# A change to a kernel

A Trainium2 kernel in raw Bass. Each change is traced through the code before it is run; then its result is given, and at the end why.

## The inputs

From the reference program:

~~~python
D_MODEL = 1024
BATCH = 1
SEQ = 256
DEPTH = 1
CHUNK = 64
EPS = 1e-6
A_HEADS = 8
A_DK = 128
A_DV = 128
A_QK = A_HEADS * A_DK
A_V = A_HEADS * A_DV
CONV_W = 4
CONV_CH = 2 * A_QK + A_V
B_HEADS = 8
B_DK = 128
B_DV = 128
B_K = B_HEADS * B_DK
B_V = B_HEADS * B_DV
IN_SPLITS = (A_QK, A_QK, A_V, A_HEADS, A_HEADS, A_V, B_K, B_V, B_K, B_V, D_MODEL, D_MODEL)
IN_WIDTH = 3 * A_QK + 2 * A_V + 2 * A_HEADS + 2 * B_K + 2 * B_V + 2 * D_MODEL
N_KEYS = 128
N_EXPERTS = N_KEYS * N_KEYS
P_HEADS = 8
P_DKEY = 256
P_DHALF = P_DKEY // 2
P_TOPK = 16
P_TOKEN_BLOCK = 128
DEPTH_2 = 2
N_MIXERS = 2
N_POOL_LAYERS = (DEPTH_2 + 1) // 2
N_ATTN_LAYERS = DEPTH_2 // 2
ALPHA = (2.0 * DEPTH_2) ** 0.25
BETA = (8.0 * DEPTH_2) ** -0.25
LN_EPS = 1e-5
POOL_WINDOWS = (2, 4, 8, 16)
N_GROUPS = len(POOL_WINDOWS)
GROUP_W = D_MODEL // N_GROUPS
HEAD_DIM = 64
N_HEADS = D_MODEL // (2 * HEAD_DIM)
V_DIM = 2 * HEAD_DIM
D_ATTN = N_HEADS * V_DIM
Q_BLOCK = 128
NUM_BUCKETS = 32
def setup_inputs(seed=0):
    out = dict(first_inputs(seed))
    for name, value in second_inputs(seed + 1).items():
        if name != "x":
            out[name + "_2"] = value
    return out
def setup_inputs(seed=0):
    import zlib
    import numpy as np
    out = dict(_drawn_inputs(seed))
    spreads = {}
    factors = {'a_onorm': 3.794,
     'b_lower_bound': 4.545,
     'b_onorm': 3.921,
     'final_norm': 2.739,
     'pool_scale_2': 8.0,
     'subln_g_2': 8.0}
    for name, (base, spread) in spreads.items():
        noise = np.random.default_rng([zlib.crc32(name.encode()), seed]).standard_normal(out[name].shape)
        drawn = base * np.exp(spread * noise) if base else spread * noise
        out[name] = jnp.asarray(drawn.astype(out[name].dtype))
    for name, factor in factors.items():
        out[name] = (out[name] * factor).astype(out[name].dtype)
    return out
~~~

## The kernel

This version passes the check below. Parts that the changes do not touch are left out, as marked.

~~~python
from contextlib import ExitStack
import numpy as np
import concourse.bass as bass
from concourse import mybir
F32 = mybir.dt.float32
I32 = mybir.dt.int32
U32 = mybir.dt.uint32
ALU = mybir.AluOpType
ACT = mybir.ActivationFunctionType
AX_X = mybir.AxisListType.X
P = 128
D = 1024
T = 256
TILES = T // P
# ... lines 15 to 51 left out
PLAN += WEIGHTS[[x for x, _ in WEIGHTS].index("ff0"):]
# ... lines 53 to 87 left out
    groups = [((s <= t) & (s > t - w)) / np.minimum(t + 1, w) - (s == t) for w in WINDOWS]
    m = np.stack(groups, 1).astype(np.float32)
    return np.ascontiguousarray(m.reshape(TILES, P, len(WINDOWS), T).transpose(1, 0, 2, 3))
def rel_bucket(n):
    large = 16 + (np.log(np.maximum(n, 1) / 16) / np.log(8.0) * 16).astype(np.int64)
    return np.where(n < 16, n, np.minimum(large, 31))
PARTS = 10
GATE_A, Q_A, K_A, V_A, F_B, I_B, Q_B, GATE_B, MIX_A, MIX_B = range(PARTS)
SCRATCH = TILES * PARTS * D
STATE_A, STATE_B, KEPT_IN = 12, 13, 14
KEPT = SCRATCH + D * KEPT_IN
NORM_G, NORM_B = SCRATCH + 10 * D, SCRATCH + 11 * D
# ... lines 100 to 106 stand in the diff
class Signal:
    def __init__(self, ctx, nc, name):
        self.sem = ctx.enter_context(nc.semaphore(name))
        self.base = 0
    def count(self, n):
        return self.sem, self.base + n
class Chain:
    def __init__(self, ctx, nc, name):
        self.sem = ctx.enter_context(nc.semaphore(name))
        self.n, self.turn = 0, 0
    def next(self):
        self.n += 1
        return self.sem
    def made(self, behind=0):
        return self.sem, self.turn + (self.n - behind)
# ... lines 122 to 143 left out
class Core:
    def __init__(self, nc, ctx, dram):
# ... lines 146 to 152 left out
        self.main = self.sb("main", [P, MAIN])
        self.small = self.sb("small", [P, 768])
# ... lines 155 to 169 left out
        self.x_loaded = sig("x_loaded")
# ... lines 171 to 186 left out
        self.dve_chain = Chain(ctx, nc, "dve_chain")
# ... lines 188 to 191 left out
    def next(self, name):
        if name not in self.named:
            self.named[name] = Signal(self.ctx, self.nc, name)
        self.raised[name] = self.raised.get(name, 0) + 1
        return self.named[name].sem
    def count(self, name, n=1):
        if name not in self.named:
            self.named[name] = Signal(self.ctx, self.nc, name)
        return self.named[name].count(n)
# ... lines 201 to 204 left out
    def up(self, name):
        self.risen[name] = self.risen.get(name, 0) + 1
        return self.flag(name)
    def at(self, name, m=0, n=1):
        return self.flag(name), PER_TILE.get(name, 1) * m + n
# ... lines 210 to 217 left out
        for at, row in ((NORM_G, f"ln_{name[:-1]}_g{name[-1]}"), (NORM_B, f"ln_{name[:-1]}_b{name[-1]}")):
# ... lines 219 to 236 left out
        at = WALL_AT[first:first + max(n, 0)]
# ... lines 238 to 383 left out
def read_turned_tile(c, act, dst, nth):
    for n in (0, 2):
        act.wait_ge(*c.turned.count(2 * nth + n // 2 + 1))
# ... lines 387 to 391 left out
def read_turned(c, eng, dst, nth):
    for n in range(4):
        eng.wait_ge(*c.turned.count(4 * nth + n + 1))
# ... lines 395 to 399 left out
def rms_norm(c, first=False):
    nc = c.nc
    g, squared = c.area(NORM_G, D), c.area(10 * D, TILES, D)
    out = c.area(6 * D, TILES, D) if first else c.x
    row_in = c.ahead_loaded.base
    stat = c.small[:, 0:16]
    squares, variance, root, scale = (stat[:, 2 * n:2 * n + 2] for n in range(4))
    loads = 16 * 4 if first else 0
    with nc.Block() as block:
        @block.sync
        def _(sp):
            if first:
                for m in range(TILES):
                    sp.dma_start(c.x[:, m, :], c.dram["x"][m]).then_inc(c.x_loaded.sem, 16)
                sp.dma_start(g, c.dram["norm1"]).then_inc(c.loaded.sem, 16)
                sp.dma_start(c.mat("ident"), c.dram["mats"][:, MAT["ident"], :]).then_inc(c.loaded.sem, 16)
                sp.dma_start(c.w_conv[:, :, :], c.dram["w_conv"]).then_inc(c.loaded.sem, 16)
                sp.dma_start(c.w_bt[:, :, :], c.dram["w_bt"]).then_inc(c.loaded.sem, 16)
                for n in range(2):
                    sp.dma_start(c.panels[:, n, :], c.dram["wall"][n]).then_inc(c.panel_loaded[n].sem, 16)
            else:
                for dst, src in ((c.area(POOL_AT, TILES * len(WINDOWS), T),
                                  c.dram["pool_m"].rearrange("p m g t -> p (m g) t")),
                                 (c.area(POOL_AT + 8 * T, 2 * len(WINDOWS), 2 * P),
                                  c.dram["pool_w"].rearrange("p g k n -> p (g k) n")),
                                 (c.area(POOL_AT + 8 * T + 16 * P, D), c.dram["rows"][ROW["pool_scale"]])):
                    sp.dma_start(dst, src).then_inc(c.pool_loaded.sem, 16)
        @block.scalar
        def _(act):
            if first:
                for n in range(4):
                    act.sem_inc(c.bank_read[n].sem, 1)
# ... lines 432 to 451 stand in the diff
                dve.wait_ge(c.ahead_loaded.sem, row_in)
# ... lines 453 to 458 stand in the diff
                pe.wait_ge(*c.loaded.count(loads))
                for m in range(TILES):
                    pe.wait_ge(*c.count("normed", m + 1))
                turn(c, pe, out)
    c.loaded.base += loads
    if first:
        c.turned.base += 4
    c.end_stage()
class Project:
    def __init__(self, c):
        self.raw = c.area(SCRATCH, 3 * HEADS, T + 4)
        self.main = c.main[:, 0:SCRATCH].rearrange("p (m n t) -> p m n t", m=TILES, t=P)
        self.bt = c.ps[:, 4, 0:32]
def project_sync(c, sp):
    for dst, src in ((c.mats[:, 1:, :], c.dram["mats"][:, 1:, :]), (c.masks[:, :, :], c.dram["masks"]),
                     (c.onorm[:, :, :], c.dram["onorms"]), (c.small[:, A_LOG:A_LOG + 8], c.dram["a_log"]),
                     (c.small[:, A_LOG + 8:A_LOG + 16], c.dram["dt_bias"]),
                     (c.small[:, IOTA:IOTA + TOPK], c.dram["iota"]),
# ... lines 477 to 480 left out
def project_tensor(c, pe):
# ... lines 482 to 488 left out
    pe.wait_ge(*c.consts_loaded.count(16 * 8))
def project_scalar(c, act):
    t = Project(c)
    act.wait_ge(*c.at("zeros"))
    def silu(n):
        act.wait_ge(*c.at("conv", 0, n + 1))
        x = t.main[:, :, HEADS * (Q_A + n):HEADS * (Q_A + n + 1), :]
        act.activation(x, x, ACT.Silu).then_inc(c.act_chain.next(), 1)
# ... lines 497 to 511 left out
    act.wait_ge(*c.act_chain.made())
    act.wait_ge(*c.consts_loaded.count(16 * 8))
def project_vector(c, dve):
    t = Project(c)
    dve.memset(t.raw[:, :, 0:3], 0.0).then_inc(c.up("zeros"), 1)
    for q in range(COUNT["conv"]):
        for j in range(2):
# ... lines 519 to 521 left out
            for tap in range(CONV_W):
                for k in range(2):
# ... lines 524 to 528 left out
                    else:
                        dve.wait_ge(*c.dve_chain.made(behind=1))
                        ins = dve.scalar_tensor_tensor(out=out, in0=src, scalar=w, in1=out,
                                                       op0=ALU.mult, op1=ALU.add)
                    ins.then_inc(c.dve_chain.next(), 1)
        if q % 2:
            dve.wait_ge(*c.dve_chain.made())
            dve.memset(c.small[:, 700:701], 0.0).then_inc(c.up("conv"), 1)
    dve.wait_ge(*c.consts_loaded.count(16 * 8))
    dve.wait_ge(*c.at("bt"))
class Units:
    def __init__(self, c, names):
        self.c, self.names = c, list(names)
        self.at = {x: i for i, x in enumerate(self.names)}
# ... lines 543 to 549 left out
    def emptied(self, name):
        assert self.names[self.n] == name, (name, self.names[self.n])
        u = self.at[name]
        return self.c.pair_read[u % 2].count(u // 2)
# ... lines 554 to 556 left out
    def full(self, name):
        u = self.at[name]
        return self.c.pair_full[u % 2].count(u // 2 + 1)
    def freed(self, name):
        return self.c.pair_read[self.at[name] % 2].sem
    def read_out(self, name):
        u = self.at[name]
        return self.c.pair_read[u % 2].count(u // 2 + 1)
    def close(self):
        n = len(self.names)
        assert self.n == n, (self.n, n)
        for p in range(2):
            self.c.pair_full[p].base += (n + 1 - p) // 2
# ... lines 570 to 577 stand in the diff
        dve.wait_ge(*c.dve_chain.made())
    dve.wait_ge(*c.at(f"{of}_squares", m))
    step(dve.tensor_reduce(stat[:, 0:8], squared, AX_X, ALU.add))
    dve.tensor_scalar(stat[:, 8:16], stat[:, 0:8], 1.0 / DH, EPS, ALU.mult, ALU.add)\
       .then_inc(c.up(f"{of}_mean"), 1)
# ... lines 583 to 589 stand in the diff
DIAG_RING = 8
BEHIND = 3
UV = 2 * D
PANELS_FROM = 12
PANELS_UNTIL = 56
PARTS_FROM = 76
CHOICE_FREE = 40
DELTA_FREE = 6
GROUPS = ((0, 1), (1, 1), (2, 2), (4, 2), (6, 2))
CHOICE_PANELS, CHOICE_SCORES = {1: (1,), 2: (2, 3)}, {1: 2, 2: 3, 3: 4}
GROUP_AT = {first * TOPK: g for g, (first, _) in enumerate(GROUPS)}
class Experts:
# ... lines 602 to 628 left out
        self.buf_of, self.before, self.turn = [], [], []
# ... lines 630 to 676 left out
    def dot(self, dve, r):
# ... lines 678 to 680 left out
        dve.scalar_tensor_tensor(out=u, in0=u, scalar=1.0, in1=self.c.row(m, H2), op0=ALU.mult, op1=ALU.mult,
                                 accum_out=self.dots_at[:, m, q:q + 1]).then_inc(self.dotted, 1)
# ... lines 683 to 705 left out
    def weigh(self, act, first):
# ... lines 707 to 711 left out
        for k in range(GROUP):
            act.activation(self.weights[:, m, q + k:q + k + 1], self.gates[:, m, q + k:q + k + 1], ACT.Copy,
                           scale=self.dots_at[:, m, q + k:q + k + 1]).then_inc(self.weight_made, 1)
        for k in range(GROUP):
# ... lines 716 to 721 left out
            act.activation(self.diags[self.of_pe(r) % DIAG_RING], self.c.mat("ident"), ACT.Copy,
                           scale=self.weights[:, m, q + k:q + k + 1]).then_inc(self.diag_made, 1)
# ... lines 724 to 740 left out
def finish_vector(c, dve):
    rows = c.experts
    for m in range(TILES):
# ... lines 744 to 746 left out
        dve.tensor_tensor(x, x, rows.y(m), ALU.add).then_inc(c.dve_chain.next(), 1)
        dve.wait_ge(rows.summed, rows.of_pe(end))
        dve.wait_ge(*c.dve_chain.made())
# ... lines 750 to 766 left out
class Delta:
    def __init__(self, c, m):
        slot = lambda n: c.area(SCRATCH + D * n, HEADS, P)
        self.gate, self.qT, self.kT, self.vT = (c.part(m, a) for a in (GATE_A, Q_A, K_A, V_A))
        self.k_t, self.g_run, self.decay, self.N, self.a_qk, self.X, self.Y, self.PX, self.N_l = (
            slot(n) for n in range(9))
        self.squares, self.roots = (self.N, self.a_qk), (self.X, self.Y)
        self.b_diag, self.kb, self.wT, self.o = self.N_l, self.g_run, self.decay, self.X
        self.v_t = self.v_new = self.vT
        self.u = self.X if m else self.v_new
        self.q_dec, self.e_cols, self.k_dec = self.qT, self.PX, self.k_t
        self.S = slot(STATE_A)
        sm = c.small
        self.beta, self.z, self.z_abs, self.lnp, self.g = (
            sm[:, 16 * n:16 * n + 16].rearrange("p (m h) -> p m h", m=TILES) for n in range(5))
        self.neg_a, self.a_log, self.dt_bias = sm[:, 80:88], c.small[:, A_LOG:A_LOG + 8], c.small[:, A_LOG + 8:A_LOG + 16]
        self.e_g, self.bg = sm[:, 96:112], sm[:, 160:168]
        self.stat = sm[:, 176 + 32 * m:208 + 32 * m]
        self.un = lambda name: f"delta{m}.{name}"
def delta_scalar(c, m, act):
    t, un = Delta(c, m), c.un
# ... lines 788 to 791 left out
    for x, out in zip((t.kT, t.qT), t.squares):
        act.activation(out, x, ACT.Square).then_inc(c.up("squares"), 1)
    if m == 0:
# ... lines 795 to 797 left out
        act.activation(t.lnp, t.z_abs, ACT.Exp, scale=-1.0).then_inc(c.act_chain.next(), 1)
        act.wait_ge(*c.act_chain.made())
        act.activation(t.lnp, t.lnp, ACT.Ln, bias=1.0).then_inc(c.up("ln"), 1)
# ... lines 801 to 803 left out
    for n, x in enumerate(("norm_k", "norm_q")):
        act.wait_ge(*un.read_out(name(x)))
        act.activation(t.roots[n], t.roots[n], ACT.Exp, scale=-0.5).then_inc(c.up("norm_root"), 1)
# ... lines 807 to 845 left out
    gated_norm_scalar(c, act, "delta", m, t.o, t.stat, t.N)
    yield "gate"
def delta_vector(c, m, dve):
    t, un = Delta(c, m), c.un
    name = t.un
    bt = c.bt[:, :].rearrange("p (m n) -> p m n", m=TILES)
    def step(ins):
        ins.then_inc(c.dve_chain.next(), 1)
        dve.wait_ge(*c.dve_chain.made())
    if m == 0:
# ... lines 856 to 858 left out
        dve.wait_ge(*c.at("ln"))
        step(dve.scalar_tensor_tensor(out=t.g, in0=t.z, scalar=0.0, in1=t.lnp, op0=ALU.max, op1=ALU.add))
        dve.wait_ge(*c.at("exp_a"))
        step(dve.scalar_tensor_tensor(out=t.g, in0=t.g, scalar=-1.0, in1=spread(t.neg_a, TILES),
                                      op0=ALU.mult, op1=ALU.mult))
    dve.tensor_tensor(t.g_run, spread(c.mat("upto"), HEADS), along(t.g[:, m, :], P),
                      ALU.mult).then_inc(c.up("g_run"), 1)
    for n, (x, scale) in enumerate(((t.kT, 1.0), (t.qT, DH ** -0.5))):
        dve.wait_ge(*c.at("norm_root", m, n + 1))
        dve.scalar_tensor_tensor(out=x, in0=x, scalar=scale, in1=t.roots[n], op0=ALU.mult, op1=ALU.mult)\
# ... lines 869 to 935 left out
    gated_norm_vector(c, dve, "delta", m, t.o, t.gate, 0, t.stat, t.N)
    yield "gate"
def delta_tensor(c, m, pe):
    t, un = Delta(c, m), c.un
    name = t.un
    ones, ident, after = c.mat("ones"), c.mat("ident"), c.mat("after")
# ... lines 942 to 961 left out
    for n, x in enumerate(("norm_k", "norm_q")):
        pe.wait_ge(*c.at("squares", m, n + 1))
        wide(x, ones, t.squares[n])
# ... lines 965 to 1037 left out
class Hgrn:
    def __init__(self, c, m):
        self.gate, self.f, self.v, self.qT = (c.part(m, a) for a in (GATE_B, F_B, I_B, Q_B))
        slot = lambda n: c.area(SCRATCH + D * n, HEADS, P)
        if m == 0:
            slots = [slot(9), slot(10), slot(11)] + [c.part(0, a) for a in (Q_A, K_A, V_A)]
        else:
            slots = [slot(n) for n in range(6)]
        self.both, self.a_qk, self.log_f, self.k_t, self.kT, self.span = slots
        self.lb, self.lb1 = c.part(1, I_B), c.part(1, Q_B)
        self.e_b, self.q_dec, self.k_dec, self.o, self.squared = (
            self.span, self.both, self.kT, self.log_f, self.a_qk)
        self.S = slot(STATE_B)
        self.stat = c.small[:, 304 + 32 * m:336 + 32 * m]
        self.un = lambda name: f"hgrn{m}.{name}"
def hgrn_scalar(c, m, act):
    t, un = Hgrn(c, m), c.un
# ... lines 1055 to 1061 left out
    act.activation(t.k_t, t.f, ACT.Copy, scale=-1.0, bias=1.0).then_inc(c.up("k_b"), 1)
# ... lines 1063 to 1092 left out
    gated_norm_scalar(c, act, "hgrn", m, t.o, t.stat, t.squared)
    yield "gate"
def hgrn_vector(c, m, dve):
    t, un = Hgrn(c, m), c.un
    name = t.un
    def step(ins):
        ins.then_inc(c.dve_chain.next(), 1)
        dve.wait_ge(*c.dve_chain.made())
# ... lines 1101 to 1143 left out
    gated_norm_vector(c, dve, "hgrn", m, t.o, t.gate, 1, t.stat, t.squared)
    yield "gate"
def hgrn_tensor(c, m, pe):
    t, un = Hgrn(c, m), c.un
# ... lines 1148 to 1201 left out
class Tile:
    def __init__(self, c, m):
        base = SCRATCH if m else 0
        slot = lambda n, *shape: c.area(base + D * n, *shape)
        self.o_a, self.o_b, self.g_a, self.g_b = (c.row(m, a) for a in (GATE_A, GATE_B, MIX_A, MIX_B))
        self.aT, self.bT, self.mixT = (slot(n, KC, P) for n in (1, 2, 3))
        self.norm_row, self.squared = slot(4, D), slot(5, D)
        self.h2, self.x = c.row(m, H2), c.x[:, m, :]
        self.h2T = c.xT[:, :, m * P:(m + 1) * P]
        self.stat = c.small[:, 400 + 4 * m:404 + 4 * m]
        at = lambda n, *shape: c.area(base + 512 * n, *shape)
        self.qT = [at(n, 4, P) for n in (0, 1)]
        self.scores = [at(n, 4, N_KEYS) for n in (2, 3)]
        self.keys = slot(2, 2 * P_HEADS, N_KEYS)
        self.left, self.cand = at(8, 4, N_KEYS), at(9, 2, TOPK * TOPK)
        self.cand_left, self.hot = at(10, 2, TOPK * TOPK), at(8, 2, TOPK, TOPK)
        tops = base + 512 * 11
        self.top, self.best = c.area(tops, 4, TOPK), c.area(tops + 128, 2, TOPK)
        self.top_at, self.best_at = c.area(tops + 64, 4, TOPK), c.area(tops + 160, 2, TOPK)
        self.half_at = [c.area(tops + 192 + 32 * n, 2, TOPK) for n in range(2)]
        self.named = [c.area(tops + 256 + 32 * n, 2, TOPK) for n in range(2)]
        self.top_key = c.area(tops + 320, 4, TOPK)
        self.iota, self.total = c.small[:, IOTA:IOTA + TOPK], c.small[:, 408 + 8 * m:416 + 8 * m]
        self.experts = c.area(KEPT, TILES, SLOTS)[:, m]
        self.gates = c.area(KEPT + 256, TILES, P_HEADS, TOPK)[:, m]
        self.first = FIRST[f"branch_a.{m}"]
        self.names = [f"{x}.{m}" for x in ("branch_a", "branch_b", "w_out")]
        self.pq = f"w_pq.{m}"
        self.un = lambda name: f"choose{m}.{name}"
    def scores_of(self, g):
        first, n = GROUPS[g]
        return self.scores[first // 2 % 2][:, 2 * (first % 2):2 * (first % 2) + 2 * n, :]
def tile_tensor(c, m, pe):
    t, un = Tile(c, m), c.un
# ... lines 1236 to 1278 left out
    def score(g):
        x = t.un(f"scores{g}")
        if g == 0:
            pe.wait_ge(*c.keys_loaded.count(16 * (m + 1)))
# ... lines 1283 to 1309 left out
def tile_scalar(c, m, act):
    t, un = Tile(c, m), c.un
    if m:
        act.wait_ge(*c.at("hgrn_done", m))
    yield "turn_a"
    if m == 0:
        act.wait_ge(*c.at("hgrn_done", m))
    read_turned_tile(c, act, t.aT, 4 * m)
    yield "turn_b"
    read_turned_tile(c, act, t.bT, 4 * m + 1)
    yield "a"
    yield "b"
    read_turned_tile(c, act, t.mixT, 4 * m + 2)
    yield "mix"
    yield "out"
# ... lines 1325 to 1332 stand in the diff
        bank = 2 * ((FIRST[t.pq] + j) % 2)
        if half == 0:
            act.wait_ge(*c.at("first_head", m))
        else:
            act.wait_ge(c.panel_done.sem, FIRST[t.pq] + j + 1)
        if j >= 2:
            act.wait_ge(*un.full(t.un(f"scores{j - 1}")))
        ks = slice(0, 4) if half is None else slice(2 * half, 2 * half + 2)
        act.activation(t.qT[j % 2][:, ks, :], c.ps[:, bank, :].rearrange("p (k t) -> p k t", k=4)[:, ks, :],
                       ACT.Copy).then_inc(c.bank_read[bank].sem, 1)
    def score(g):
        x = t.un(f"scores{g}")
# ... lines 1345 to 1369 left out
def tile_vector(c, m, dve):
    t, un, chain = Tile(c, m), c.un, c.dve_chain
    def step(ins):
        ins.then_inc(chain.next(), 1)
        dve.wait_ge(*chain.made())
# ... lines 1375 to 1383 left out
            yield "a"
    for b in (0, 2):
        dve.wait_ge(c.bank_read[b].sem, c.uses_at[f"mix.{m}"][b])
    dve.tensor_tensor(t.g_a, t.g_a, t.g_b, ALU.add).then_inc(c.up("mix"), 1)
    yield "b"
    yield "mix"
    for q in range(2):
        dve.wait_ge(c.panel_done.sem, t.first + 4 + q + 1)
        bank = 2 * ((t.first + q) % 2)
        at = c.x[:, m, q * HALF:(q + 1) * HALF]
        dve.tensor_tensor(at, at, c.ps[:, bank, :], ALU.add).then_inc(c.bank_read[bank].sem, 1)
    yield "out"
# ... lines 1396 to 1402 stand in the diff
    yield "norm"
    for stop in ("pq0a", "scores0", "pq0b", "scores1"):
        yield stop
    def top16(values, left, top, at, groups):
        at = at.bitcast(U32)
        for g in range(groups):
            dve.max(top[:, g, 0:8], values[:, g, :]).then_inc(chain.next(), 1)
        dve.wait_ge(*chain.made())
        for g in range(groups):
            dve.match_replace(left[:, g, :], top[:, g, 0:8], values[:, g, :], LOWEST).then_inc(chain.next(), 1)
            dve.max_index(at[:, g, 0:8], top[:, g, 0:8], values[:, g, :]).then_inc(chain.next(), 1)
        dve.wait_ge(*chain.made())
        for g in range(groups):
            dve.max(top[:, g, 8:16], left[:, g, :]).then_inc(chain.next(), 1)
        dve.wait_ge(*chain.made())
        for g in range(groups):
            dve.max_index(at[:, g, 8:16], top[:, g, 8:16], left[:, g, :]).then_inc(chain.next(), 1)
        dve.wait_ge(*chain.made())
    pairs_of = t.top.rearrange("p (h s) k -> p h s k", s=2)
    keys_of = t.top_key.rearrange("p (h s) k -> p h s k", s=2)
    for g, (first, n) in enumerate(GROUPS):
# ... lines 1424 to 1442 left out
        dve.tensor_scalar(halves[0], where, 4, None, ALU.logical_shift_right).then_inc(chain.next(), 1)
        dve.tensor_scalar(halves[1], where, TOPK - 1, None, ALU.bitwise_and).then_inc(chain.next(), 1)
        step(dve.tensor_copy(t.top_key[:, 0:2 * n], top_at.bitcast(U32)))
        for x, half in zip(half_at, halves):
            dve.tensor_copy(x, half).then_inc(chain.next(), 1)
        dve.wait_ge(*chain.made())
# ... lines 1449 to 1455 left out
        step(dve.scalar_tensor_tensor(out=named[0], in0=named[0], scalar=float(N_KEYS), in1=named[1],
                                      op0=ALU.mult, op1=ALU.add))
# ... lines 1458 to 1461 left out
        step(dve.reciprocal(total, total))
# ... lines 1463 to 1473 left out
def mixers_sync(c, sp):
    for m in range(TILES):
        t = Tile(c, m)
# ... lines 1477 to 1490 left out
def mixers_order():
    order, slots = [], [0]
    def part(of, *stops):
        for stop in stops:
            order.append((of, stop))
# ... lines 1496 to 1501 left out
    def panel(m, n=1):
        for _ in range(n):
            at = next(beside[m])
# ... lines 1505 to 1527 left out
    at = next(beside[0])
# ... lines 1529 to 1669 left out
    for stop in ("rms", "pooled", "mixed", "ln", "turn"):
# ... lines 1671 to 1675 left out
def units_in(order):
    units = []
    for of, stop in order:
        m = int(of[-1]) if of[-1].isdigit() else 0
        table = {"delta": delta_units(m), "hgrn": hgrn_units(m), "tile": CHOOSE_UNITS}.get(of[:-1], {})
        units += [f"{'choose' if of.startswith('tile') else of[:-1]}{of[-1]}.{x}" for x in table.get(stop, [])]
# ... lines 1682 to 1688 left out
def walk(order, programs):
    for of, stop in order:
        if of in programs:
            for reached in programs[of]:
                if reached == stop:
                    break
            else:
                raise AssertionError((of, stop))
def mixers(c, out):
# ... lines 1698 to 1700 left out
    with nc.Block() as block:
        @block.tensor
        def _(pe):
            programs = {"rows": c.experts.tensor(pe), "pool0": pool_tensor(c, 0, pe)}
            for m in range(TILES):
                programs.update({f"delta{m}": delta_tensor(c, m, pe), f"hgrn{m}": hgrn_tensor(c, m, pe),
                                 f"tile{m}": tile_tensor(c, m, pe), f"beside{m}": beside_tensor(c, m, pe)})
            project_tensor(c, pe)
            walk(order, programs)
            second_tensor(c, pe)
        @block.sync
        def _(sp):
            project_sync(c, sp)
            mixers_sync(c, sp)
# ... lines 1715 to 1721 stand in the diff
            for m in range(TILES):
                programs.update({f"delta{m}": delta_scalar(c, m, act), f"hgrn{m}": hgrn_scalar(c, m, act),
                                 f"tile{m}": tile_scalar(c, m, act), f"read{m}": beside_scalar(c, m, act)})
            project_scalar(c, act)
            walk(order, programs)
            second_scalar(c, act)
        @block.vector
        def _(dve):
            programs = {"rows": c.experts.vector(dve), "finish": finish_vector(c, dve),
                        "pool0": pool_vector(c, 0, dve)}
            for m in range(TILES):
                programs.update({f"delta{m}": delta_vector(c, m, dve), f"hgrn{m}": hgrn_vector(c, m, dve),
                                 f"tile{m}": tile_vector(c, m, dve)})
            project_vector(c, dve)
            walk(order, programs)
            second_vector(c, dve)
# ... lines 1738 to 1741 left out
class Second:
    def __init__(self, c, m):
        slot = lambda n, *shape: c.area(D * n, *(shape or (D,)))
        self.x = c.x[:, m, :]
        self.xT = c.xT[:, :, m * P:(m + 1) * P]
        self.final_row = slot(10)
        self.mats = [slot(17, len(WINDOWS), T), slot(19)[:, 0:512].rearrange("p (g t) -> p g t", g=len(WINDOWS))]
        self.pool_w = slot(32, 2 * len(WINDOWS), 2 * P)
        self.pool_scale = slot(20)
        self.normed = slot(23) if m == 0 else self.x
        self.first = slot(23)
        self.pooled = slot(24 if m == 0 else 13, KC, P)
        self.mixed = slot(25 if m == 0 else 14)
        self.centred, self.squared = (slot(8), slot(24)) if m == 0 else (slot(15), slot(14))
        self.rows = [(slot(a), slot(a + 1)) for a in (21, 11, 21, 11)]
        self.stat = c.small[:, 440 + 16 * m:456 + 16 * m]
        self.banks = c.ps[:, 4 + 2 * m:6 + 2 * m, :].rearrange("p b n -> p (b n)")
        self.sums = c.row_sums[:, m, :]
def pool_scalar(c, m, act):
# ... lines 1761 to 1768 stand in the diff
                   ACT.Copy).then_inc(c.up("pooled_read"), 1)
    yield "pooled"
    yield "mixed"
    yield from norm_scalar(c, 0, m, act)
def pool_vector(c, m, dve):
    t = Second(c, m)
    def step(ins):
        ins.then_inc(c.dve_chain.next(), 1)
        dve.wait_ge(*c.dve_chain.made())
# ... lines 1778 to 1784 stand in the diff
    yield "rms"
    yield "pooled"
    dve.wait_ge(c.pool_loaded.sem, 16 * 4)
    dve.wait_ge(*c.at("mixed", m))
    step(dve.tensor_tensor(t.mixed, c.ps[:, 6:8, :].rearrange("p b n -> p (b n)"), t.pool_scale, ALU.mult))
    step(dve.scalar_tensor_tensor(out=t.x, in0=t.normed, scalar=ALPHA, in1=t.mixed,
                                  op0=ALU.mult, op1=ALU.add, accum_out=t.sums[:, 0:1]))
    yield "mixed"
    yield from norm_vector(c, 0, m, dve)
def pool_tensor(c, m, pe):
    t = Second(c, m)
# ... lines 1796 to 1807 left out
    mm.then_inc(c.up("pooled"), 1)
    yield "pooled"
    pe.wait_ge(*c.at("pooled_read", m))
    for g in range(len(WINDOWS)):
        for k in range(2):
            mm = pe.matmul(c.ps[:, 6 + g // 2, (g % 2) * T:(g % 2 + 1) * T],
                           t.pooled[:, 2 * g + k, :], t.pool_w[:, 2 * g + k, :], start=(k == 0), stop=(k == 1))
    mm.then_inc(c.up("mixed"), 1)
    yield "mixed"
    yield from norm_tensor(c, 0, m, pe)
def norm_scalar(c, idx, m, act):
    t, n = Second(c, m), 2 * idx + m
# ... lines 1820 to 1827 stand in the diff
        act.activation(t.xT, t.banks.rearrange("p (k t) -> p k t", k=KC), ACT.Copy).then_inc(c.up("xT_read"), 1)
    yield "turn"
def norm_vector(c, idx, m, dve, parts=1):
    t, n = Second(c, m), 2 * idx + m
    neg_mean, squares, variance, root, scale = (t.stat[:, k:k + 1] for k in range(4, 9))
    g, b = t.rows[idx]
    if parts == 2:
        dve.tensor_tensor(t.sums[:, 0:1], t.sums[:, 0:1], t.sums[:, 1:2], ALU.add).then_inc(c.dve_chain.next(), 1)
        dve.wait_ge(*c.dve_chain.made())
    dve.tensor_scalar(neg_mean, t.sums[:, 0:1], -1.0 / D, None, ALU.mult).then_inc(c.up("ln_mean"), 1)
    dve.wait_ge(*c.at("ln_mean", n))
    dve.wait_ge(c.ln_rows_loaded.sem, 32 * (idx + 1))
    dve.scalar_tensor_tensor(out=t.centred, in0=t.x, scalar=neg_mean, in1=g,
                             op0=ALU.add, op1=ALU.mult).then_inc(c.dve_chain.next(), 1)
# ... lines 1842 to 1849 stand in the diff
    yield "turn"
def norm_tensor(c, idx, m, pe):
    t, n = Second(c, m), 2 * idx + m
    yield "ln"
    if idx < 3:
        pe.wait_ge(*c.at("ln_done", n))
        for k in range(KC):
            mm = pe.transpose(t.banks[:, k * P:(k + 1) * P], t.x[:, k * P:(k + 1) * P], c.mat("ident"))
        mm.then_inc(c.up("x_turned"), 1)
    yield "turn"
def all_of(program):
    for _ in program:
# ... lines 1862 to 1917 left out
        self.up = c.area(D * 15, 2, TILES, P)
# ... lines 1919 to 1964 left out
def combine_x(c, i, dve):
    t = Seven(c, 0)
    (a11, a12), (a21, a22) = t.xT
    def step(ins):
        ins.then_inc(c.dve_chain.next(), 1)
        dve.wait_ge(*c.dve_chain.made())
# ... lines 1971 to 1987 left out
def seven_vector(c, i, q, dve):
# ... lines 1989 to 1992 left out
    def step(ins):
        ins.then_inc(c.dve_chain.next(), 1)
        dve.wait_ge(*c.dve_chain.made())
    dve.wait_ge(c.one_kept.sem, u + 1)
    dve.tensor_tensor(t.gate[:, :, 0, :], p[2], t.one, ALU.add).then_inc(c.dve_chain.next(), 1)
    dve.wait_ge(c.six_done.sem, u + 1)
    step(dve.tensor_tensor(t.total, p[6], t.one, ALU.add))
    dve.tensor_tensor(t.with_seven, p[7], t.total, ALU.add).then_inc(c.dve_chain.next(), 1)
# ... lines 2001 to 2009 left out
    up, down = f"ff{i}", f"down{i}"
# ... lines 2011 to 2053 left out
    up, uses = f"ff{i}", c.uses_at[f"ff{i}"]
# ... lines 2055 to 2061 left out
def feed_vector(c, i, dve):
    up, down, uses = f"ff{i}", f"down{i}", c.uses_at[f"ff{i}"]
# ... lines 2064 to 2078 left out
    for m in range(TILES):
        t = Second(c, m)
# ... lines 2081 to 2084 left out
        dve.scalar_tensor_tensor(out=t.x, in0=t.x, scalar=ALPHA, in1=t.banks, op0=ALU.mult, op1=ALU.add,
                                 accum_out=t.sums[:, 0:1]).then_inc(c.dve_chain.next(), 1)
        dve.wait_ge(*c.dve_chain.made())
        all_of(norm_vector(c, 2 * i + 1, m, dve))
ATTENTION_UNITS = ["s0.0", "s0.1", "s1.0", "s1.1", "s1.2", "s1.3", "a0.0", "o0", "a1.0", "a1.1", "o1", "t0", "t1"]
class Attention:
    def __init__(self, c):
        slot = lambda n, *shape: c.area(D * n, *shape)
        self.qkT, self.v = slot(0, 2 * HEADS, T), slot(4, TILES, HEADS, DH)
        self.aT, self.o = slot(6, HEADS * TILES, P), slot(17, TILES, HEADS, DH)
        self.squared = slot(9, HEADS, DH)
        self.bias = slot(26, HEADS, T)
        self.s = [slot(28, 2 * HEADS, P), slot(30, 2 * HEADS, T)]
        at = D * 25
        self.lam_p, self.unseen = c.area(at, 4, HEAD_DIM), c.area(at + 256, P)
        self.lam_prod = c.area(at + 384, 2, HEAD_DIM)
        sm = c.small
        self.lam = sm[:, 32:36]
        self.stat = [sm[:, 64:96], sm[:, 144:176]]
        self.top, self.total = ([sm[:, at + 16 * m:at + 16 * m + 16] for m in range(TILES)] for at in (0, 96))
        self.un = lambda name: f"attention.{name}"
def attention_tensor(c, pe):
    t, un = Attention(c), c.un
# ... lines 2108 to 2165 left out
def attention_scalar(c, act):
    t, un = Attention(c), c.un
# ... lines 2168 to 2177 left out
    for m in range(TILES):
        act.wait_ge(*c.at("neg_top", m))
        for k in range(2 * HEADS):
            act.activation(t.s[m][:, k, :], t.s[m][:, k, :], ACT.Exp, bias=t.top[m][:, k:k + 1],
                           accum_out=t.total[m][:, k:k + 1]).then_inc(c.up("p"), 1)
        for j in range(2):
            bank = wait_product(c, act, "v", m, j)
            act.activation(flat(t.v[:, j, 4 * m:4 * m + 4, :]), c.ps[:, bank, :], ACT.Copy)\
               .then_inc(c.bank_read[bank].sem, 1)
    for m in range(TILES):
        for kt in range(m + 1):
            x = name(f"a{m}.{kt}")
            act.wait_ge(*un.full(x))
            act.activation(t.aT[:, kt * HEADS:(kt + 1) * HEADS, :], un.view(x), ACT.Copy).then_inc(un.freed(x), 1)
        x = name(f"o{m}")
        act.wait_ge(*un.full(x))
        act.activation(t.o[:, m], un.view(x), ACT.Copy).then_inc(un.freed(x), 1)
# ... lines 2195 to 2201 stand in the diff
        act.activation(c.xT[:, :, m * P:(m + 1) * P], un.view(x), ACT.Copy).then_inc(un.freed(x), 1)
def attention_vector(c, dve):
    t, un = Attention(c), c.un
    name = t.un
    def step(ins):
        ins.then_inc(c.dve_chain.next(), 1)
        dve.wait_ge(*c.dve_chain.made())
    dve.wait_ge(c.bias_loaded.sem, 48)
    step(dve.tensor_tensor(t.bias[:, :, P:T], t.bias[:, :, P:T], spread(t.unseen, HEADS), ALU.add))
    g = c.onorm[:, 2, :]
    step(dve.tensor_scalar(g, g, 1.0 - LAMBDA_INIT, None, ALU.mult))
# ... lines 2213 to 2234 left out
    for m in range(TILES):
        dve.wait_ge(*c.at("p", m, 2 * HEADS))
        step(dve.reciprocal(t.total[m], t.total[m]))
        second = t.total[m].rearrange("p (h s) -> p h s", s=2)[:, :, 1]
        step(dve.tensor_scalar(second, second, t.lam[:, 0:1], None, ALU.mult))
        step(dve.tensor_tensor(t.s[m], t.s[m], along(t.total[m], P * (m + 1)), ALU.mult))
        by_head = t.s[m].rearrange("p (h s) k -> p h s k", s=2)
        dve.tensor_tensor(by_head[:, :, 0, :], by_head[:, :, 0, :], by_head[:, :, 1, :],
                          ALU.add).then_inc(c.up("a"), 1)
    for m in range(TILES):
        stat, o = t.stat[m], t.o[:, m]
        dve.wait_ge(*c.at("o_sq", m))
        step(dve.tensor_reduce(stat[:, 0:8], t.squared, AX_X, ALU.add))
# ... lines 2248 to 2254 stand in the diff
            bank = wait_product(c, dve, "w_o", q, m)
            at = c.x[:, m, q * HALF:(q + 1) * HALF]
            dve.scalar_tensor_tensor(out=at, in0=at, scalar=ALPHA, in1=c.ps[:, bank, :], op0=ALU.mult,
                                     op1=ALU.add, accum_out=c.row_sums[:, m, q:q + 1])\
               .then_inc(c.bank_read[bank].sem, 1)
        for q in range(COUNT["w_o"]):
# ... lines 2261 to 2266 stand in the diff
    pe.wait_ge(*c.at("xT_read", 0))
    pool = pool_tensor(c, 1, pe)
    walk([("pool1", "mixed")], {"pool1": pool})
    products_by_tile(c, pe, "ff0", (0, 1), 0, True)
    all_of(pool)
    pe.wait_ge(*c.at("xT_read", 1))
    products_by_tile(c, pe, "ff0", (0, 1), 1, True)
    feed_tensor(c, 0, pe)
    all_of(norm_tensor(c, 1, 0, pe))
    attention_tensor(c, pe)
    c.uses_at["w_o"] = list(c.bank_uses)
# ... lines 2278 to 2301 left out
def second_early_sync(c, sp):
    t = Second(c, 0)
# ... lines 2304 to 2312 left out
def ln_rows_sync(c, sp, idx):
    name = LN_ROWS[idx]
    if idx >= 2:
        sp.wait_ge(*c.at("ln_done", 2 * (idx - 2) + 1))
    for dst, kind in zip(Second(c, 0).rows[idx], "gb"):
        sp.dma_start(dst, c.dram["rows"][ROW[f"ln_{name[:-1]}_{kind}{name[-1]}"]])\
          .then_inc(c.ln_rows_loaded.sem, 16)
def second_sync(c, sp, out):
    rows, t = c.experts, Attention(c)
# ... lines 2322 to 2341 left out
    sp.wait_ge(*c.stored.count(16 * TILES))
# ... lines 2343 to 2354 left out
    at = np.cumsum([0, D, D, D, HEADS, HEADS, D, D, D, D, D, D, D])
# ... lines 2356 to 2359 left out
        gate, up, down = (a[n][i] for n in ("w_gate_2", "w_up_2", "w_down_2"))
# ... lines 2361 to 2410 left out
~~~

## The check

Each version is built for the chip and then run in the instruction-level simulator with its race detector on. The run must end, and the outputs must be finite and agree with the reference within bounds. A version can fail by a data race, a semaphore race, a deadlock, NaN or inf, wrong values, a read of memory that it has not written, or a refusal by the build. The simulator fills memory that was never written with NaN and refuses most reads of bytes that still belong to an earlier tile.

## Change 1, to the kernel above

~~~diff
--- before.py
+++ after.py
@@ -100,7 +100,7 @@
 LOW_0, LOW_1 = KEPT, SCRATCH + D * STATE_B
 POOL_AT = SCRATCH
 H2, DIAGS = MIX_A, MIX_B
-A_LOG, IOTA = 256, 720
+A_LOG, IOTA, MINUS_HALF = 256, 720, 744
 ONCE = ("bt_done", "bt", "zeros", "exp_a", "z_abs", "ln", "beta", "low_diff", "q_dec", "kb", "k_dec", "q_dec_b", "k_dec_b", "low", "lam_sums", "lam_exp")
 PER_TILE = {"squares": 2, "norm_root": 2, "unit_rows": 2, "N_l": LEVELS, "both": 2 * LEVELS, "sum_read": 2, "p": 2 * HEADS,
             "best_less_max": 5, "gate_exp": 5, "experts_named": 5, "gates_made": 5}
@@ -432,20 +432,20 @@
                 for n in range(2):
                     act.sem_inc(c.pair_read[n].sem, 1)
                 act.wait_ge(*c.x_loaded.count(16 * TILES))
-            for m in range(TILES):
-                act.activation(squared[:, m, :], c.x[:, m, :], ACT.Square,
-                               accum_out=squares[:, m:m + 1]).then_inc(c.next("square"), 1)
-            act.wait_ge(*c.count("variance"))
-            act.activation(root, variance, ACT.Sqrt).then_inc(c.next("root"), 1)
+            act.activation(squared[:, 0, :], c.x[:, 0, :], ACT.Square,
+                           accum_out=squares[:, 0:1]).then_inc(c.next("square"), 1)
             if first:
                 read_turned(c, act, c.xT, 0)
         @block.vector
         def _(dve):
-            dve.wait_ge(*c.count("square", TILES))
+            dve.wait_ge(*c.x_loaded.count(16 * TILES))
+            dve.scalar_tensor_tensor(out=squared[:, 1, :], in0=c.x[:, 1, :], scalar=1.0, in1=c.x[:, 1, :],
+                                     op0=ALU.mult, op1=ALU.mult, accum_out=squares[:, 1:2])\
+               .then_inc(c.dve_chain.next(), 1)
+            dve.wait_ge(*c.dve_chain.made())
+            dve.wait_ge(*c.count("square"))
             dve.tensor_scalar(variance, squares, 1.0 / D, EPS, ALU.mult, ALU.add).then_inc(c.next("variance"), 1)
-            dve.wait_ge(*c.count("root"))
-            dve.reciprocal(scale, root).then_inc(c.dve_chain.next(), 1)
-            dve.wait_ge(*c.dve_chain.made())
+            dve.wait_ge(*c.count("scale"))
             if first:
                 dve.wait_ge(*c.loaded.count(loads))
             else:
@@ -453,6 +453,12 @@
             for m in range(TILES):
                 dve.scalar_tensor_tensor(out=out[:, m, :], in0=c.x[:, m, :], scalar=scale[:, m:m + 1],
                                          in1=g, op0=ALU.mult, op1=ALU.mult).then_inc(c.next("normed"), 1)
+        @block.gpsimd
+        def _(pool):
+            pool.memset(c.small[:, MINUS_HALF:MINUS_HALF + 8], -0.5).then_inc(c.next("minus_half"), 1)
+            pool.wait_ge(*c.count("minus_half"))
+            pool.wait_ge(*c.count("variance"))
+            pool.tensor_tensor(scale, variance, c.small[:, MINUS_HALF:MINUS_HALF + 2], ALU.pow).then_inc(c.next("scale"), 1)
         @block.tensor
         def _(pe):
             if first:
@@ -570,8 +576,9 @@
             self.c.pair_read[p].base += (n + 1 - p) // 2
 def gated_norm_scalar(c, act, of, m, o, stat, squared):
     act.activation(squared, o, ACT.Square).then_inc(c.up(f"{of}_squares"), 1)
-    act.wait_ge(*c.at(f"{of}_mean", m))
-    act.activation(stat[:, 16:24], stat[:, 8:16], ACT.Sqrt).then_inc(c.up(f"{of}_root"), 1)
+    if m:
+        act.wait_ge(*c.at(f"{of}_mean", m))
+        act.activation(stat[:, 16:24], stat[:, 8:16], ACT.Sqrt).then_inc(c.up(f"{of}_root"), 1)
 def gated_norm_vector(c, dve, of, m, o, gate, which, stat, squared):
     def step(ins):
         ins.then_inc(c.dve_chain.next(), 1)
@@ -583,7 +590,8 @@
     step(dve.tensor_tensor(o, o, spread(c.onorm[:, which, :], HEADS), ALU.mult))
     step(dve.tensor_tensor(gate, gate, o, ALU.mult))
     dve.wait_ge(*c.at(f"{of}_root", m))
-    step(dve.reciprocal(stat[:, 24:32], stat[:, 16:24]))
+    if m:
+        step(dve.reciprocal(stat[:, 24:32], stat[:, 16:24]))
     dve.tensor_tensor(gate, gate, along(stat[:, 24:32], DH), ALU.mult).then_inc(c.up(f"{of}_done"), 1)
 GROUP = 2
 ADD_EVERY = 4
@@ -1325,8 +1333,9 @@
     for b in (0, 2):
         act.wait_ge(c.bank_read[b].sem, c.uses_at[f"out.{m}"][b])
     act.activation(t.squared, t.x, ACT.Square, accum_out=t.stat[:, 0:1]).then_inc(c.up("x_squares"), 1)
-    act.wait_ge(*c.at("x_mean", m))
-    act.activation(t.stat[:, 2:3], t.stat[:, 1:2], ACT.Sqrt).then_inc(c.up("x_root"), 1)
+    if m:
+        act.wait_ge(*c.at("x_mean", m))
+        act.activation(t.stat[:, 2:3], t.stat[:, 1:2], ACT.Sqrt).then_inc(c.up("x_root"), 1)
     read_turned_tile(c, act, t.h2T, 4 * m + 3)
     yield "norm"
     def project(j, half=None):
@@ -1396,7 +1405,8 @@
     dve.wait_ge(*c.at("x_squares", m))
     dve.tensor_scalar(t.stat[:, 1:2], t.stat[:, 0:1], 1.0 / D, EPS, ALU.mult, ALU.add).then_inc(c.up("x_mean"), 1)
     dve.wait_ge(*c.at("x_root", m))
-    step(dve.reciprocal(t.stat[:, 3:4], t.stat[:, 2:3]))
+    if m:
+        step(dve.reciprocal(t.stat[:, 3:4], t.stat[:, 2:3]))
     dve.wait_ge(*c.norm_row_loaded.count(16 * (m + 1)))
     dve.scalar_tensor_tensor(out=t.h2, in0=t.x, scalar=t.stat[:, 3:4], in1=t.norm_row,
                              op0=ALU.mult, op1=ALU.mult).then_inc(c.up("h2"), 1)
@@ -1715,7 +1725,9 @@
             second_sync(c, sp, out)
         @block.gpsimd
         def _(pool):
+            early_roots_gpsimd(c, pool)
             c.experts.gpsimd(pool)
+            second_gpsimd(c, pool)
         @block.scalar
         def _(act):
             programs = {"rows": c.experts.scalar(act), "pool0": pool_scalar(c, 0, act)}
@@ -1761,8 +1773,9 @@
     t = Second(c, m)
     act.wait_ge(*c.at("sum_read", m, 2))
     act.activation(t.mixed, t.x, ACT.Square, accum_out=t.stat[:, 0:1]).then_inc(c.up("y_squares"), 1)
-    act.wait_ge(*c.at("y_mean", m))
-    act.activation(t.stat[:, 2:3], t.stat[:, 1:2], ACT.Sqrt).then_inc(c.up("y_root"), 1)
+    if m == 0:
+        act.wait_ge(*c.at("y_mean", m))
+        act.activation(t.stat[:, 2:3], t.stat[:, 1:2], ACT.Sqrt).then_inc(c.up("y_root"), 1)
     yield "rms"
     act.wait_ge(*c.at("pooled", m))
     act.activation(t.pooled.rearrange("p k t -> p (k t)"), c.ps[:, 4:6, :].rearrange("p b n -> p (b n)"),
@@ -1778,7 +1791,8 @@
     dve.wait_ge(*c.at("y_squares", m))
     dve.tensor_scalar(t.stat[:, 1:2], t.stat[:, 0:1], 1.0 / D, EPS, ALU.mult, ALU.add).then_inc(c.up("y_mean"), 1)
     dve.wait_ge(*c.at("y_root", m))
-    step(dve.reciprocal(t.stat[:, 3:4], t.stat[:, 2:3]))
+    if m == 0:
+        step(dve.reciprocal(t.stat[:, 3:4], t.stat[:, 2:3]))
     dve.wait_ge(c.final_loaded.sem, 16)
     dve.scalar_tensor_tensor(out=t.normed, in0=t.x, scalar=t.stat[:, 3:4], in1=t.final_row,
                              op0=ALU.mult, op1=ALU.mult).then_inc(c.up("y_normed"), 1)
@@ -1820,8 +1834,9 @@
     neg_mean, squares, variance, root = (t.stat[:, k:k + 1] for k in range(4, 8))
     act.wait_ge(*c.at("ln_mean", n))
     act.activation(t.squared, t.x, ACT.Square, bias=neg_mean, accum_out=squares).then_inc(c.up("ln_squares"), 1)
-    act.wait_ge(*c.at("ln_variance", n))
-    act.activation(root, variance, ACT.Sqrt).then_inc(c.up("ln_root"), 1)
+    if n == 0:
+        act.wait_ge(*c.at("ln_variance", n))
+        act.activation(root, variance, ACT.Sqrt).then_inc(c.up("ln_root"), 1)
     yield "ln"
     if idx < 3:
         act.wait_ge(*c.at("x_turned", n))
@@ -1842,8 +1857,9 @@
     dve.wait_ge(*c.at("ln_squares", n))
     dve.tensor_scalar(variance, squares, 1.0 / D, LN_EPS, ALU.mult, ALU.add).then_inc(c.up("ln_variance"), 1)
     dve.wait_ge(*c.at("ln_root", n))
-    dve.reciprocal(scale, root).then_inc(c.dve_chain.next(), 1)
-    dve.wait_ge(*c.dve_chain.made())
+    if n == 0:
+        dve.reciprocal(scale, root).then_inc(c.dve_chain.next(), 1)
+        dve.wait_ge(*c.dve_chain.made())
     dve.scalar_tensor_tensor(out=t.x, in0=t.centred, scalar=scale, in1=b,
                              op0=ALU.mult, op1=ALU.add).then_inc(c.up("ln_done"), 1)
     yield "ln"
@@ -2195,7 +2211,6 @@
         act.wait_ge(*un.read_out(x))
         act.activation(t.squared, t.o[:, m], ACT.Square).then_inc(c.up("o_sq"), 1)
         act.wait_ge(*c.at("o_mean", m))
-        act.activation(t.stat[m][:, 16:24], t.stat[m][:, 8:16], ACT.Sqrt).then_inc(c.up("o_root"), 1)
     for m in range(TILES):
         x = name(f"t{m}")
         act.wait_ge(*un.full(x))
@@ -2248,7 +2263,6 @@
         dve.tensor_scalar(stat[:, 8:16], stat[:, 0:8], 1.0 / DH, LN_EPS, ALU.mult, ALU.add).then_inc(c.up("o_mean"), 1)
         step(dve.tensor_tensor(o, o, spread(g, HEADS), ALU.mult))
         dve.wait_ge(*c.at("o_root", m))
-        step(dve.reciprocal(stat[:, 24:32], stat[:, 16:24]))
         dve.tensor_tensor(o, o, along(stat[:, 24:32], DH), ALU.mult).then_inc(c.up("o_normed"), 1)
     for m in range(TILES):
         for q in range(COUNT["w_o"]):
@@ -2261,6 +2275,35 @@
             bank = 2 * ((FIRST["w_o"] + q) % 2) + m
             dve.wait_ge(c.bank_read[bank].sem, c.uses_at["w_o"][bank])
         all_of(norm_vector(c, 2, m, dve, parts=2))
+def early_roots_gpsimd(c, pool):
+    minus_half = c.small[:, MINUS_HALF:MINUS_HALF + 8]
+    for of, t in (("delta", Delta(c, 0)), ("hgrn", Hgrn(c, 0))):
+        pool.wait_ge(*c.at(f"{of}_mean"))
+        pool.tensor_tensor(t.stat[:, 24:32], t.stat[:, 8:16], minus_half, ALU.pow).then_inc(c.up(f"{of}_root"), 1)
+    t = Tile(c, 0)
+    pool.wait_ge(*c.at("x_mean"))
+    pool.tensor_tensor(t.stat[:, 3:4], t.stat[:, 1:2], minus_half[:, 0:1], ALU.pow).then_inc(c.up("x_root"), 1)
+def second_gpsimd(c, pool):
+    minus_half = c.small[:, MINUS_HALF:MINUS_HALF + 8]
+    def ln(idx, m):
+        stat = Second(c, m).stat
+        pool.wait_ge(*c.at("ln_variance", 2 * idx + m))
+        pool.tensor_tensor(stat[:, 8:9], stat[:, 6:7], minus_half[:, 0:1], ALU.pow).then_inc(c.up("ln_root"), 1)
+    stat = Second(c, 1).stat
+    pool.wait_ge(*c.at("y_mean", 1))
+    pool.wait_ge(*c.at("y_root", 0))
+    pool.tensor_tensor(stat[:, 3:4], stat[:, 1:2], minus_half[:, 0:1], ALU.pow).then_inc(c.up("y_root"), 1)
+    pool.wait_ge(*c.at("ln_root", 0))
+    ln(0, 1)
+    for m in range(TILES):
+        ln(1, m)
+    for m in range(TILES):
+        stat = Attention(c).stat[m]
+        pool.wait_ge(*c.at("o_mean", m))
+        pool.tensor_tensor(stat[:, 24:32], stat[:, 8:16], minus_half, ALU.pow).then_inc(c.up("o_root"), 1)
+    for idx in (2, 3):
+        for m in range(TILES):
+            ln(idx, m)
 def second_tensor(c, pe):
     pe.wait_ge(*c.at("sum_read", 1, 2))
     c.uses_at["ff0"] = list(c.bank_uses)
~~~

### Trace

1. The hunks in order.
 - Constants: `MINUS_HALF = 744`, columns of `c.small`.
 - `rms_norm`: ACT squares row 0, DVE squares row 1, and the new Pool block makes `minus_half` and `scale`; `root` goes.
 - `gated_norm_*`: for m=0 the root and reciprocal go, and so does ACT's wait on the mean.
 - `tile_*`: the same for `x_root`, m=0.
 - `mixers` gpsimd: `early_roots_gpsimd` before the experts, `second_gpsimd` after them.
 - `pool_*`: Pool takes `y_root` for m=1.
 - `norm_*`: Pool takes `ln_root` for n≥1.
 - Attention: Pool takes `o_root`; ACT keeps its `o_mean` wait.
 - The two new functions.

2. Columns. `self.small` is [P, 768]. Columns 744..751 lie inside it. IOTA covers 720..735, the memset at 700 covers one column, A_LOG covers 256..271, and the Second stats run 440..471. None overlaps. Pool writes -0.5 and waits `minus_half` itself before its first read, and later Pool users come after that in the Pool stream. A different Q7 core writing the bytes is not involved, because in the memset and the `pow` instructions here each partition belongs to the same core.

3. `rms_norm` data. `stat` splits into squares 0:2, variance 2:4, root 4:6, scale 6:8. ACT writes column 0 and raises `square` once. DVE first waits `x_loaded` at 32, writes column 1, waits `dve_chain.made()`, then waits `square` at 1 before `tensor_scalar(variance, squares, ...)`. Both columns are therefore complete. Pool waits `variance`, reads 2:4 and writes 6:8; DVE waits `scale` before `scale[:, m:m+1]`. `squared` at 10D..12D has disjoint rows for the two engines and no printed reader. `out` is 6D..8D and `g` is at 30D, so neither is clobbered. DVE's completed write precedes the `normed` increments on which PE waits, so later users of 11D reached through the turned rows are ordered.

4. Operand legality. Every `pow` operand is fp32 in SBUF with matching width: 2 and 2, 8 and 8, 1 and 1. The Trainium skill's GPSIMD Engine Reference allows elementwise two-input work on that engine and bars PSUM; no PSUM operand occurs. The skill does not say whether `pow` is one of the ops. The base is a mean square plus a positive EPS, so x^-0.5 is finite and equals the former sqrt and reciprocal.

5. Does `delta_root` have two unordered incrementers? Pool raises it for m=0, ACT for m=1. DVE for m=0 executes `dve.wait_ge(*c.at("delta_root", 0))`, value 1. ACT's m=1 root waits `delta_mean` at 2, which DVE raises in its m=1 gated norm. With tile 0's gate walked first, the second increment is possible only after DVE has seen the first. The same chain holds for `hgrn_root` and `x_root`. The walk order itself is left out.

6. What else did ACT's removed wait on `delta_mean` protect? For m=0, `squared` is `t.N`, slot 3. DVE reads it in `tensor_reduce(stat[:, 0:8], squared, ...)`. For m=1, ACT writes `t.squares`, which is (N, a_qk), slots 3 and 4. Formerly the ACT mean wait put that write after the reduce. Lines 788 to 791, just ahead of the write, are left out, as is the walk. Related evidence: the m=1 roots use slots 5 and 6, and slot 5 is `o` of tile 0, which DVE reads after `delta_mean` in `tensor_tensor(gate, gate, o, ...)`. The mean wait never covered that read, so tile 1 must be ordered behind DVE's later work by some other wait. Whether that wait stands before the squares or only before the roots is not printed. This remains open, without a printed failure.

7. The same question for `hgrn` m=0: its `squared` is slot 10, while Hgrn m=1 takes slots 0 to 5 and Delta takes 0 to 8. No printed ACT write returns to slot 10 next. For tile 0, `t.squared` is never read elementwise, only its accumulator column is, and ACT's following instruction is `read_turned_tile` for h2, whose source DVE makes after `x_root`. That closes.

8. Pool order against deadlock. `early_roots_gpsimd` waits `delta_mean`, `hgrn_mean`, `x_mean` at 1 each. Hgrn m=0 keeps `a_qk`, `k_t` and others in slots and in `part(0, Q_A/K_A/V_A)`, the buffers of delta0's q, k, v, so its gate naturally follows delta0's use. Expert gathers for tile 0 need indices chosen from h2, which depends on `x_root` of tile 0, so holding the experts behind three early roots closes no printed cycle. DVE's row work consumes gathers only later. Tile 1's three early-stage roots stay on ACT, so a Pool queue busy with gathers does not hold them.

9. `second_gpsimd`. It first waits `y_mean` at 2 and `y_root` at 1, then raises `y_root` to 2. ACT supplies the first increment only. It then waits `ln_root` at 1, from ACT for n=0, before raising to 2 for n=1. Next come n=2 and 3, the two `o_root`, then n=4, 5, 6, 7. DVE runs idx 0, idx 1 from `feed_vector` with i=0, attention, `norm_vector(c, 2, ...)`, then idx 3. The orders agree. Tile 1's y needs the experts' gathers finished, and those are issued before this function, so Pool does not wait on its own future work.

10. Columns in the second half. The unpack gives squares 5, variance 6, root 7, scale 8. Pool reads 6:7 and writes 8:9; y uses 1 and 3; attention uses 8:16 and 24:32. Each matches its DVE reader. DVE overwrites a variance only in the next norm of that tile, after it has waited the previous `ln_root`, so Pool's read is over.

11. ACT waits removed in `norm_scalar` and `pool_scalar`. The squared rows have no elementwise reader there. DVE rewrites `t.x` only after `ln_squares`, or in `pool_vector` after `y_squares`, keeping ACT's read safe. ACT next waits `x_turned` or `pooled` for those tiles. In attention DVE does read `t.squared`, and there `act.wait_ge(*c.at("o_mean", m))` survives, so the m=1 Square cannot overtake the m=0 reduce. That closes.

12. Weighing. No certain fault appears on the printed lines. The riskiest access is ACT's tile 1 squares over slot 3 after the lost `delta_mean` wait. No printed line closes it; the nearest support is the need, shown in step 6, for a later ordering on slot 5. If that ordering sits too late, the first failure is a data race. The new Pool roots themselves are closed by `dve.wait_ge(*c.at(f"{of}_root", m))` and its siblings. The forecast is a pass, with that reservation.

Verdict before the run: it passes the check (chance of passing: 77 in 100).

### Result

The version passed the check. It also gave the right result on a Trainium2 chip.

## Why change 1 passed

A near version failed with a data race:

~~~text
RaceCondition: Single-core race (core 0)
WRITE(main) without proper synchronization with prior op READ(main) which is DVE instruction #1187, but this WRITE is only synchronized with DVE instructions through #1186.
Prior Instruction I-10215 : DVE TensorReduce wait:S[o_sq]>=1 out=[dt.float32@small_set+64:[[768, 128], [1, 8]]] in=[dt.float32@main_set+9216:[[35840, 128], [128, 8], [1, 128]]] op=AluOpType.add axis=AxisListType.X  update:S[dve_chain]++1
Current Instruction I-7882 : ACT Activation wait:S[pair_read1]>=61 out=[dt.float32@main_set+9216:[[35840, 128], [1, 1024]]] in=[dt.float32@main_set+18432:[[35840, 128], [1, 1024]], 0, 1, 0] func=ActivationFunctionType.Square  update:S[o_sq]++1
~~~

From that version to this one:

~~~diff
--- before.py
+++ after.py
@@ -2211,4 +2211,5 @@
         act.wait_ge(*un.read_out(x))
         act.activation(t.squared, t.o[:, m], ACT.Square).then_inc(c.up("o_sq"), 1)
+        act.wait_ge(*c.at("o_mean", m))
     for m in range(TILES):
         x = name(f"t{m}")
~~~

In attention both tiles' squares share `t.squared`, slot 9 of `main`. ACT writes it with `act.activation(t.squared, t.o[:, m], ACT.Square)` and DVE reads it with `dve.tensor_reduce(stat[:, 0:8], t.squared, ...)`. The change moves the root to Pool, so ACT no longer needs the mean as data. The kept line `act.wait_ge(*c.at("o_mean", m))` now serves only to hold the tile 1 Square behind the tile 0 reduce. DVE raises `o_mean` in the `tensor_scalar` that follows `step(...)`, and `step` waits on `dve_chain`. Thus `o_mean` at 1 shows that the reduce has completed.

The near version lacks exactly that line. Its message names the pair. I-10215 is the DVE TensorReduce reading `main` at 9216 (9 × 1024) and writing `small` at 64, tile 0's stat. I-7882 is the ACT Square writing 9216 from 18432 (18 × 1024), tile 1 of `o`. The Square waits on `pair_read1` at 61, and by the message it is ordered behind DVE only through #1186, while the reduce is #1187.

The deciding rule is the message's: a write needs a wait that covers the earlier read by another engine. The overview page agrees that engines are ordered only by semaphores. Pool's root is tied in by `o_mean` before it and DVE's `o_root` wait after it. The changed version also passed on a chip; no chip result is given for the near version.

The trace in hindsight. The forecast was right, and step 11 decided it: the surviving `o_mean` wait keeps "the m=1 Square" from overtaking "the m=0 reduce", the very pair in the message.

Step 11 has a false clause: "ACT next waits `x_turned` or `pooled` for those tiles". That wait stands under `if idx < 3`, so after idx 3 there is none.

Steps 5, 6 and 8 leaned on the left-out walk order or waits. Step 12 ranked slot 3 as the riskiest access; the passing version does not show that race in the simulator. The pass also settles that `pow` builds on Pool and that the Pool order does not deadlock. Which left-out wait covers slot 3 stays unprinted.

To carry over. When an engine's computation moves elsewhere and its wait seems to lose its purpose, check whether that wait also kept the engine's next write to a shared scratch buffer behind another engine's read.
